# A change to a kernel

A Trainium2 kernel in Tile. Each change is traced through the code before it is run; then its result is given, and at the end why.

## The inputs

From the reference program:

~~~python
D_MODEL = 1024
BATCH = 1
SEQ = 512
DEPTH = 1
DN_HEADS = 8
DN_HEAD_DIM = 128
DN_WIDTH = DN_HEADS * DN_HEAD_DIM
CONV_K = 5
CHUNK = 64
MLA_HEADS = 8
Q_LORA = 512
KV_LORA = 256
NOPE_DIM = 128
ROPE_DIM = 64
V_DIM = 128
QK_DIM = NOPE_DIM + ROPE_DIM
MLA_WIDTH = MLA_HEADS * V_DIM
ROPE_THETA = 10000.0
Q_BLOCK = 128
N_EXPERTS = 16
CAPACITY_FACTOR = 2
D_EXPERT = 1024
N_BRANCHES = 2
N_MOD = 6
EPS = 1e-6
IN_SPLITS = (3 * DN_WIDTH,
             DN_WIDTH,
             2 * DN_HEADS,
             2 * DN_HEADS,
             Q_LORA,
             KV_LORA,
             ROPE_DIM,
             N_BRANCHES * D_MODEL)
N_IN = sum(IN_SPLITS)
kernel_name = 'hybrid_gdn_mla_ec_block'
~~~

The reference program's inputs, by name, type and shape:

~~~text
x: float32 [1, 512, 1024]
c: float32 [1, 1024]
positions: int32 [1, 512]
w_mod: float32 [1, 1024, 6144]
b_mod: float32 [1, 6144]
g_mix: float32 [1, 1024]
w_in: float32 [1, 1024, 7008]
conv_w: float32 [1, 5, 3072]
a_log: float32 [1, 2, 8]
dt_bias: float32 [1, 2, 8]
dn_o_gain: float32 [1, 128]
q_gain: float32 [1, 512]
w_uq: float32 [1, 512, 1536]
kv_gain: float32 [1, 256]
w_ukv: float32 [1, 256, 2048]
w_o_dn: float32 [1, 1024, 1024]
w_o_mla: float32 [1, 1024, 1024]
w_out: float32 [1, 1024, 1024]
g_ffn: float32 [1, 1024]
w_router: float32 [1, 1024, 16]
w_gate: float32 [1, 16, 1024, 1024]
w_up: float32 [1, 16, 1024, 1024]
w_down: float32 [1, 16, 1024, 1024]
g_final: float32 [1024]
~~~

## The kernel

This version passes the check below. Parts that the changes do not touch are left out, as marked.

~~~python
from contextlib import ExitStack
import numpy as np
import concourse.bass as bass
import concourse.tile as tile
from concourse import mybir
from concourse._compat import with_exitstack
F32 = mybir.dt.float32
F32R = mybir.dt.float32r
BF16 = mybir.dt.bfloat16
I32 = mybir.dt.int32
AF = mybir.ActivationFunctionType
OP = mybir.AluOpType
AX = mybir.AxisListType
PSUM = bass.MemoryType.PSUM
DRAM = bass.MemoryType.DRAM
EPS = 1e-6
S = 512
D = 1024
NE = 16
CAP = 64
COL_Z = 3072
COL_B = 4096
COL_CQ = 4128
COL_CKV = 4640
COL_KR = 4896
COL_G = 4960
INV_FREQ = [float.fromhex(s) for s in (
# ... lines 28 to 33 left out
def block_kernel(ctx: ExitStack, tc: tile.TileContext, x, c, positions, w_mod, b_mod, g_mix, w_in, conv_w,
# ... lines 35 to 38 left out
    def tap(name, ap):
        if dbg is not None and name in dbg:
            sp.dma_start(dbg[name], ap)
    regions = []
    def close_all():
        for r in reversed(regions):
            r.close()
    ctx.callback(close_all)
    class Region:
        def __init__(self, name, side="right", space=None, bufs=1):
            kw = {} if space is None else {"space": space}
            if space is None:
                kw["side"] = side
            regions.append(self)
            self.stack = ExitStack()
            self.pool = self.stack.enter_context(tc.tile_pool(name=name, bufs=bufs, reuse_waits="tile", **kw))
        def __call__(self, name, n=512, dt=F32, bufs=1, tag=None, p=128):
            shape = [p] + (list(n) if isinstance(n, (list, tuple)) else [n])
            return self.pool.tile(shape, dt, name=name, bufs=bufs, tag=tag or name)
        def close(self):
            self.stack.close()
# ... lines 60 to 62 left out
    dram = ctx.enter_context(tc.tile_pool(name="scratch", bufs=1, space=DRAM))
    pmm = Region("pmm", space=PSUM)
    def bank(name, bufs=2, reg=None):
        return (reg or pmm)(name if reg else "mm", 512, bufs=bufs)
    def mm(o, lhsT, rhs, start=True, stop=True):
        return pe.matmul(o, lhsT, rhs, start=start, stop=stop)
    def mm3(o, lh, ll, rh, rl, start, stop):
        mm(o, lh, rh, start, False)
        mm(o, lh, rl, False, False)
        mm(o, ll, rh, False, stop)
    def sub(eng, o, a, b):
        eng.tensor_tensor(o, a, b, op=OP.subtract)
    def split(hi, lo, src, eng=None):
        act.activation(hi, src, AF.Copy)
        sub(eng or dve, lo, src, hi.bitcast(F32))
# ... lines 78 to 81 left out
    sil32 = cmx("sil32", [8, 32])
    dve.tensor_copy(sil32, sil_c[:, :, None].to_broadcast([128, 8, 32]))
    jp = cmx("jp", 128, I32)
    pool.iota(jp, pattern=[[1, 128]], base=0, channel_multiplier=-1)
    ident = cst("ident", 128)
    dve.tensor_scalar(ident, jp, 0.0, None, op0=OP.is_equal)
# ... lines 88 to 94 left out
    iot = cst("iot", 64)
    pool.iota(iot, pattern=[[1, 64]], base=1, channel_multiplier=0, allow_small_or_imprecise_dtypes=True)
    rc = cmx("rc", 4)
    vec = cmx("vec", 128)
    vecT = cmx("vecT", 128)
    mod_d = dram.tile([1, 6144], F32, name="mod_d")
    W_BUFS = 4
    lo_eng, lo_n = [0], [3]
    def wload(W, c0, n, kt, kh, by=sp):
        Wr = W.rearrange("(k p) n -> p k n", p=128)
        res = []
        for i in range(0, kt, kh):
            v = wst("wraw", 1024, bufs=W_BUFS)[:, :kh * n].rearrange("p (k n) -> p k n", k=kh)
            by.dma_start(v, Wr[:, i:i + kh, c0:c0 + n])
            res.append(v)
        return res
    def lo_engine():
        lo_eng[0] += 1
        return dve if lo_eng[0] % lo_n[0] == 0 else pool
    def wsplit(raws, n=128, c=0, eng=None):
        hi, lo = wst("wh", 1024, F32R, bufs=2), wst("wl", 1024, F32R, bufs=2)
        kh = raws[0].shape[1]
        kt = kh * len(raws)
        hv = hi[:, :kt * n].rearrange("p (k n) -> p k n", k=kt)
        lv = lo[:, :kt * n].rearrange("p (k n) -> p k n", k=kt)
        eng = eng or lo_engine()
        for i, r in enumerate(raws):
            q = slice(i * kh, (i + 1) * kh)
            split(hv[:, q], lv[:, q], r[:, :, c:c + n], eng)
        return hv, lv
    def acc8(ps, hi, lo, rh, rl, kt=8):
        for k in range(kt):
            mm3(ps, hi[:, k], lo[:, k], rh(k), rl(k), k == 0, k == kt - 1)
# ... lines 128 to 131 left out
    def proj_tiles(cols, W=None, rh=h_hi, rl=h_lo, by=(sp,), to=bank):
        W = w_in[0] if W is None else W
        i = 0
        for c0 in cols:
            raws = wload(W, c0, 256, 8, 4, by[0])
            for s in range(2):
                hi, lo = wsplit(raws, 128, 128 * s)
                ps = to(("pja", "pjb")[i % 2])
                acc8(ps, hi, lo, rh, rl)
                yield i, ps
                i += 1
    def mod_pieces(bb, reg, preg, wbuf):
        ps_m = bank("mod", 1, preg)
        bm = reg("bm", 512)
        for g in range(4):
            act.dma_start(bm[32 * g:32 * g + 32], b_mod[:, (bb * 4 + g) * 512:(bb * 4 + g + 1) * 512].to_broadcast([32, 512]))
        wr = w_mod[0].rearrange("(p j) n -> p j n", j=8)
        for j in range(8):
            for u in range(2):
                w = wbuf()
                sp.dma_start(w, wr[:, j, bb * 2048 + u * 1024:bb * 2048 + u * 1024 + 1024])
                for v in range(2):
                    g = 2 * u + v
                    mm(ps_m[32 * g:32 * g + 32, :], sil32[:, j, :], w[:, 512 * v:512 * v + 512], j == 0, j == 7)
                yield
        dve.tensor_tensor(bm, ps_m, bm, op=OP.add)
        if bb:
            for g in range(4):
                act.dma_start(mod_d[:, (bb * 4 + g) * 512:(bb * 4 + g + 1) * 512], bm[32 * g:32 * g + 1])
        yield bm
    p0 = Region("p0", space=PSUM)
    lat = [bank(f"lat{i}", 1, p0) for i in range(5)]
# ... lines 164 to 189 left out
    for j in range(8):
        p = bank("mm")
        for t in range(4):
            pe.transpose(p[:, 128 * t:128 * (t + 1)], xt[t][:, 128 * j:128 * (j + 1)], ident)
        xT.append(pre(f"xT{j}", 512))
        (dve.tensor_copy if j % 2 else act.copy)(xT[j], p)
    ABc = cmx("ABc", 16)
# ... lines 197 to 225 left out
    def lat_raw(hf, i):
        raw = wst("wraw", 1024, bufs=W_BUFS).rearrange("p (k n) -> p k n", k=4)
        c0 = lat_cols[i]
        sp.dma_start(raw, w_in[0].rearrange("(k p) n -> p k n", p=128)[:, 4 * hf:4 * hf + 4, c0:c0 + 256])
        return raw
    def lat_half(hf, i, raw):
        hi, lo = wsplit([raw], 256, eng=pool if hf == 0 and i != 1 else dve)
        for l, r in ((hi, h_hi), (hi, h_lo), (lo, h_hi)):
            for s in range(2):
                for k in range(4):
                    j, c = 4 * hf + k, slice(128 * s, 128 * s + 128)
                    mm(lat[2 * i + s], l[:, k, c], r(j), j == 0 and l is hi and r is h_hi, j == 7 and l is lo)
    mod_half(0)
    raws = [lat_raw(0, i) for i in range(3)]
    mod_half(1)
    lat.append(bank("lat5", 1, p0))
    pre.close()
    attn_d = dram.tile([8, 128, 512], F32, name="attn_d")
    mp = Region("mla")
    def tmp(name, tag, dt=F32, bufs=2):
        return mp(name, 512, dt, bufs, tag)
    def hl(name, n):
        t = [mp(f"{name}{i}", 1024, F32R) for i in range(n)]
        return [v[:, :512] for v in t], [v[:, 512:] for v in t]
    SC = 192.0 ** -0.5
# ... lines 251 to 254 left out
    fv = mp("ckvf", [4, 512], tag="pt", bufs=2)
    sqk = [tmp("sq", "t0") for _ in range(2)]
    for i in range(2):
        act.activation(sqk[i], lat[i], AF.Square)
# ... lines 259 to 274 left out
        ps = lat[2 + i]
# ... lines 276 to 307 left out
    MAGIC = 12582912.0
    C1, C2 = 6.28125, 0.0019350051879882812
    C3 = 2.0 * np.pi - C1 - C2
    PI = 3.1415925
# ... lines 312 to 328 left out
    def early(name, first):
        return bank("pT", 3, pm) if first else bank(name)
    def rope(ps, first):
        xh, xl, xs = tmp("rx", "t0", F32R), tmp("rl", "t2", F32R, 1), tmp("xs", "t3", F32, 1)
        split(xh, xl, ps)
        pp = early("rope", first)
        mm(pp, perm, xh, True, False)
        mm(pp, perm, xl, False, True)
        dve.tensor_tensor(xs, ps, cosT, op=OP.mult)
        r = tmp("rr", "t1")
        dve.tensor_tensor(r, pp, sinT, op=OP.mult)
        dve.tensor_tensor(r, r, xs, op=OP.add)
        return r
    kr = rope(kr_ps, True)
    tap("kr", kr)
    KH, KL = mp("KH", 512, F32R), mp("KL", 512, F32R)
# ... lines 345 to 395 left out
        ps = bank("qn")
# ... lines 397 to 399 left out
        ps = early("kn", h < 2)
# ... lines 401 to 405 left out
    def stage_b(h):
        qn, kn = st_["qk", h]
        QS = st_["QS", h]
# ... lines 409 to 422 left out
    def stage_c(h):
# ... lines 424 to 426 left out
        def turn(k):
            ps = bank("pT", 3, pm)
            for t in range(4):
                pe.transpose(ps[:, 128 * t:128 * t + 128], pt_[:, t, 128 * k:128 * k + 128], ident)
            pTh, pTl = tmp("pTh", "pTh", F32R), tmp("pTl", "pTl", F32R)
            split(pTh, pTl, ps)
            return pTh, pTl
        ahead = [turn(0)]
        for k in range(4):
            if k < 3:
                ahead.append(turn(k + 1))
            pTh, pTl = ahead[k]
            o = 128 * (h % 4)
# ... lines 440 to 457 left out
    def chunked(v):
        return v.rearrange("p (c n) -> p c n", n=64)
    def permuted(o, i, put):
        ic = chunked(i)
        put(o[:, :, 0], ic[:, 0:4])
        put(o[:, ::-1, 1], ic[:, 4:8])
    halves = lambda v: v.rearrange("p (t c n) -> p t c n", t=4, c=2)
    beta, nbeta, gu, negc, bt = [cmx(n, [2, 4, 8]) for n in ("beta", "nbeta", "gu", "negc", "bt")]
    E = cmx("E", [2, 4, 4, 8])
    ssq_q, ssq_k = cmx("ssq_q", [4, 8]), cmx("ssq_k", [4, 8])
    o_reg = Region("o_reg", "left")
    o_acc = [o_reg(f"o{t}", [8, 128]) for t in range(4)]
    fill = Region("fill", "left")
    kq_d = dram.tile([4, 128, 2048], F32, name="kq_d")
    tok_d = dram.tile([2, 4, 128, 1024], F32, name="tok_d")
    int_d = dram.tile([2, 4, 128, 512], F32, name="int_d")
    nd_d = [dram.tile([128, 1024], F32, name=f"nd{g}") for g in range(2)]
    td_d = [dram.tile([128, 1024], F32, name=f"td{g}") for g in range(2)]
    tt_d = [dram.tile([128, 1024], F32, name=f"tt{g}") for g in range(2)]
    def hview(d, e, h):
        return d[e].rearrange("t p (h n) -> p t h n", h=8)[:, :, h, :]
# ... lines 479 to 482 left out
    dp = Region("prep")
    pp_ = Region("pprep", space=PSUM)
    Mbd, Lbd, Mpk, Spk = [], [], [], []
    for ty in range(2):
        m, l, mk, sk = dp(f"Mbd{ty}", 128), dp(f"Lbd{ty}", 128), dp(f"Mpk{ty}", 64), dp(f"Spk{ty}", 64)
        dve.memset(m, 0.0)
        dve.memset(l, 0.0)
        for cc in range(2):
            q = slice(64 * cc, 64 * cc + 64)
            fwd = cc == ty
            j = jp[q, q]
            dve.tensor_scalar(m[q, q], j, 0.0, None, op0=OP.is_ge if fwd else OP.is_le)
            dve.tensor_scalar(l[q, q], j, 0.0, None, op0=OP.is_lt if fwd else OP.is_gt)
            dve.tensor_scalar(mk[q], j, 0.0, None, op0=OP.is_ge if fwd else OP.is_le)
            dve.tensor_scalar(sk[q], j, 0.0, None, op0=OP.is_gt if fwd else OP.is_lt)
        Mbd.append(m)
        Lbd.append(l)
        Mpk.append(mk)
        Spk.append(sk)
    Ohalf = dp("Ohalf", [2, 128])
    dve.memset(Ohalf, 0.0)
    for cc in range(2):
        dve.memset(Ohalf[64 * cc:64 * cc + 64, cc, :], 1.0)
    def decays():
        al = dp("al", [2, 16])
        for i, v in enumerate((a_log, dt_bias)):
            pool.dma_start(al[:, i, :], bass.AP(tensor=v.tensor, offset=v.offset, ap=[[0, 128], [1, 16]]))
        raw = wload(w_in[0], COL_B, 32, 8, 8)
        bh, bl = wsplit(raw, 32)
        ps = bank("ba")
        acc8(ps[:32], bh, bl, h_hi, h_lo)
        baT = dp("baT", 512, p=32, tag="gM", bufs=2)
        permuted(halves(baT), ps[:32], dve.tensor_copy)
        ps = bank("tok", 1, pp_)
        for t in range(4):
            pe.transpose(ps[:, 32 * t:32 * t + 32], baT[:, 128 * t:128 * t + 128], ident[:32, :32])
        ba = dp("ba", [4, 32])
        dve.tensor_copy(ba, ps[:, :128].rearrange("p (t n) -> p t n", t=4))
        sg = dp("sg", [4, 16])
        act.activation(sg, ba[:, :, 0:16], AF.Sigmoid)
        t_ = [dp(f"sp{i}", [4, 16]) for i in range(5)]
        bc = lambda v: v[:, None, :].to_broadcast([128, 4, 16])
        dve.tensor_tensor(t_[0], ba[:, :, 16:32], bc(al[:, 1, :]), op=OP.add)
        dve.tensor_scalar(t_[1], t_[0], 0.0, None, op0=OP.max)
        dve.tensor_scalar(t_[2], t_[0], 0.0, None, op0=OP.min)
        dve.scalar_tensor_tensor(t_[2], t_[1], -1.0, t_[2], op0=OP.mult, op1=OP.add)
        act.activation(t_[2], t_[2], AF.Exp)
        act.activation(al[:, 0, :], al[:, 0, :], AF.Exp)
        dve.tensor_scalar(t_[3], t_[2], 2.0, None, op0=OP.add)
        dve.reciprocal(t_[3], t_[3])
        dve.tensor_tensor(t_[2], t_[2], t_[3], op=OP.mult)
        dve.tensor_tensor(t_[3], t_[2], t_[2], op=OP.mult)
        dve.tensor_scalar(t_[4], t_[3], 1.0 / 17, 1.0 / 15, op0=OP.mult, op1=OP.add)
        for n in (13, 11, 9, 7, 5, 3, 1):
            dve.tensor_tensor(t_[4], t_[4], t_[3], op=OP.mult)
            dve.tensor_scalar(t_[4], t_[4], 1.0 / n, None, op0=OP.add)
        dve.tensor_tensor(t_[4], t_[4], t_[2], op=OP.mult)
        dve.scalar_tensor_tensor(t_[4], t_[4], 2.0, t_[1], op0=OP.mult, op1=OP.add)
        dve.scalar_tensor_tensor(t_[4], t_[4], -1.0, bc(al[:, 0, :]), op0=OP.mult, op1=OP.mult)
        for ty in range(2):
            for cc in range(2):
                q = slice(64 * cc, 64 * cc + 64)
                d = ty ^ cc
                dve.tensor_copy(beta[q, ty], sg[q, :, 8 * d:8 * d + 8])
                dve.tensor_copy(gu[q, ty], t_[4][q, :, 8 * d:8 * d + 8])
        ps = bank("tok", 1, pp_)
        for ty in range(2):
            for i, w in enumerate((Mbd[ty], Lbd[ty], Ohalf[:, 0, :], Ohalf[:, 1, :])):
                mm(ps[:, 128 * ty + 32 * i:128 * ty + 32 * i + 32], w, gu[:, ty].rearrange("p t h -> p (t h)"))
        act.activation(E.rearrange("p y k t h -> p (y k t h)"), ps[:, :256], AF.Exp)
        dve.tensor_scalar(negc, E[:, :, 0], -1.0, None, op0=OP.mult)
    wm = Region("wm")
    mod_g = mod_pieces(1, wm, pp_, lambda: wm("wm", 1024, bufs=2))
    z_d = dram.tile([8, 128, 512], F32, name="z_d")
    sg_d = dram.tile([16, 128, 512], F32, name="sg_d")
    fill_q = [sp]
    def filler():
        for c0, n, fn, dst in ((COL_Z, 1024, AF.Silu, z_d), (COL_G, 2048, AF.Sigmoid, sg_d)):
            for i, ps in proj_tiles(range(c0, c0 + n, 256), by=fill_q):
                zz = fill("zz", 512, bufs=2)
                act.activation(zz, ps, fn)
                act.dma_start(dst[i], zz)
                yield
    fill_g = filler()
    kq = [dp(f"kq{h}", [4, 4, 64]) for h in range(8)]
    kf, qf = [v[:, :, 0:4:3] for v in kq], [v[:, :, 1:3] for v in kq]
    def conv(ps, ft, sl):
        cv = dp("cv", 512, bufs=2)
        w = lambda d: vecT[:, 24 * d + ft:24 * d + ft + 1]
        act.activation(cv, ps, AF.Copy, scale=w(2))
        for d in (0, 1, 3, 4):
            s = d - 2
            if s < 0:
                dve.scalar_tensor_tensor(cv[:, -s:], ps[:, :512 + s], w(d), cv[:, -s:], op0=OP.mult, op1=OP.add)
            else:
                dve.scalar_tensor_tensor(cv[:, :512 - s], ps[:, s:], w(d), cv[:, :512 - s], op0=OP.mult, op1=OP.add)
        permuted(sl, cv, lambda o, i: act.activation(o, i, AF.Silu))
    def to_tok(src, e, h, scale=None):
        ps = bank("tok", 1, pp_)
        for t in range(4):
            pe.transpose(ps[:, 128 * t:128 * t + 128], src[:, 128 * t:128 * t + 128], ident)
        tk = dp("tk", 512, bufs=2)
        if scale is None:
            act.activation(tk, ps, AF.Copy)
        else:
            for t in range(4):
                act.activation(tk[:, 128 * t:128 * t + 128], ps[:, 128 * t:128 * t + 128], AF.Copy, scale=scale[:, t:t + 1])
        act.dma_start(hview(tok_d, e, h), tk.rearrange("p (t n) -> p t n", t=4))
        tap(f"tok{e}_{h}", tk)
    for e, base, feat in ((0, 8, kf), (1, 0, qf)):
        for h, ps in proj_tiles(range(128 * base, 128 * base + 1024, 256)):
            f = feat[h]
            if e == 0:
                kc = dp("kc", 512, bufs=1)
                f = halves(kc)
            conv(ps, base + h, f)
            if e == 0:
                pool.tensor_copy(feat[h], f)
            for _ in range(2):
                next(mod_g, None)
            sq = dp("sq", 512, bufs=4)
            act.activation(halves(sq), f, AF.Square)
            if h % 4 == 0:
                sqs = []
            sqs.append(sq)
            if e:
                sp.dma_start(kq_d.rearrange("t p (h n) -> p t h n", h=8)[:, :, h, :], kq[h].rearrange("p t s n -> p t (s n)"))
            if e == 0:
                to_tok(kc, 0, h)
                if h == 5:
                    decays()
            if h % 4 < 3:
                continue
            ss = bank("pja", 1, pp_)
            for i in range(4):
                mm(ss[32 * i:32 * i + 32, :], ones[:, :32], sqs[i])
            rn = dp("rn", 512)
            act.activation(rn, ss, AF.Copy)
            ps = bank("tok", 1, pp_)
            for t in range(4):
                pe.transpose(ps[:, 128 * t:128 * t + 128], rn[:, 128 * t:128 * t + 128], ident)
            dve.tensor_copy((ssq_q if e else ssq_k)[:, :, h - 3:h + 1], ps.rearrange("p (t h n) -> p t h n", t=4, h=4)[:, :, :, 0])
        if e == 0:
            rk2 = dp("rk2", [4, 8])
            dve.tensor_scalar(ssq_k, ssq_k, EPS, None, op0=OP.add)
            dve.reciprocal(rk2, ssq_k)
            act.activation(ssq_k, ssq_k, AF.Sqrt)
            for ty in range(2):
                dve.tensor_tensor(beta[:, ty], beta[:, ty], rk2, op=OP.mult)
            dve.tensor_scalar(nbeta, beta, -1.0, None, op0=OP.mult)
            dve.tensor_tensor(bt, beta, E[:, :, 1], op=OP.mult)
    b64 = lambda v: v[:, :, None].to_broadcast([128, 8, 64])
    bh8 = lambda v: v[:, None, :].to_broadcast([128, 8, 64])
    h8 = lambda v: v.rearrange("p (h n) -> p h n", h=8)
    def blocks(ty):
        for d in range(2):
            cc = d ^ ty
            for b in range(2):
                for th in range(2):
                    yield 64 * d + 32 * b + 16 * th, 64 * cc + 32 * b, th, 32 * b
    lanes_ap = lambda td, l0, n=16: td[l0:l0 + n, :].rearrange("l (j i) -> j l i", j=32)
    FT, FV = 0, 1
    for t in range(4):
        Dt = []
        for ty in range(2):
            gM = dp("gM", 512, bufs=2)
            pool.tensor_tensor(h8(gM), bh8(Mpk[ty]), b64(gu[:, ty, t]), op=OP.mult)
            psd = bank("pjb", 1, pp_)
            mm(psd, Lbd[ty], gM)
            Dx, Di = dp("Dx", 512, bufs=4), dp("Di", 512, bufs=4)
            act.activation(Dx, psd, AF.Exp)
            pool.tensor_tensor(h8(Di), h8(Dx), bh8(Mpk[ty]), op=OP.mult)
            dve.tensor_tensor(h8(Dx), h8(Dx), bh8(Spk[ty]), op=OP.mult)
            dve.tensor_tensor(h8(Dx), h8(Dx), b64(nbeta[:, ty, t]), op=OP.mult)
            Dt.append((Dx, Di))
        tt = slice(128 * t, 128 * t + 128)
        for g in range(2):
            pv = bank("gkq", 2, pp_).rearrange("p (h e n) -> p h e n", h=4, e=2)
            hs = slice(4 * g, 4 * g + 4)
            for h in range(4):
                for cc in range(2):
                    q = slice(64 * cc, 64 * cc + 64)
                    mm(pv[q, h], kf[4 * g + h][:, t, cc], kq[4 * g + h][:, t, 2 * cc:2 * cc + 2][:, ::1 - 2 * cc])
            for e in range(2):
                for ty in range(2):
                    D_ = h8(Dt[ty][e])
                    dst = nAv(ty, t) if e == 0 else D_
                    dve.tensor_tensor(dst[:, hs], pv[:, :, e], D_[:, hs], op=OP.mult)
        for ty in range(2):
            act.dma_start(int_d[ty, t], Dt[ty][1])
        for _ in range(FT):
            next(fill_g)
    def inverses(ty):
        nl, pr, T = lan("nl", 1024), lan("pr", 1024), lan("lanT", 1024)
        for l0, r0, th, c0 in blocks(ty):
            sp.dma_start(lanes_ap(nd_d[ty], l0),
                         nA[ty][th][r0:r0 + 32].rearrange("p (th n) -> p th n", n=64)[:, :, c0:c0 + 32])
        sp.dma_start(pr, nd_d[ty])
        dve.tensor_copy(nl[0:64], pr[0:64])
        dve.tensor_copy(nl[64:128], pr[64:128][:, ::-1])
        pool.memset(T, 0.0)
        pool.memset(T[:, 0:1024:33], 1.0)
        sq3 = lambda v: v.rearrange("p (a b) -> p a b", a=32)
        T3, n3 = sq3(T), sq3(nl)
        for i in range(1, 32):
            pv = pr[:, :i * i].rearrange("p (a b) -> p a b", a=i)
            nb = n3[:, 0:i, i][:, None, :].to_broadcast([128, i, i])
            dve.tensor_tensor(pv, T3[:, 0:i, 0:i], nb, op=OP.mult)
            dve.tensor_reduce(T3[:, 0:i, i], pv, axis=AX.X, op=OP.add)
        To, Tt = pr, nl
        dve.tensor_copy(To[0:64], T[0:64])
        dve.tensor_copy(To[64:128], T[64:128][:, ::-1])
        dve.tensor_copy(sq3(Tt)[0:64], T3[0:64].rearrange("p a b -> p b a"))
        dve.tensor_copy(sq3(Tt)[64:128], T3[64:128].rearrange("p a b -> p b a")[:, ::-1, ::-1])
        sp.dma_start(td_d[ty], To)
        sp.dma_start(tt_d[ty], Tt)
    inverses(0)
    lo_n[0] = 6
    for h, ps in proj_tiles(range(2048, 3072, 256), to=lambda n: bank(n, 1, pp_)):
        sl = dp("sq", 512, bufs=4)
        for _ in range(0):
            next(mod_g, None)
        conv(ps, 16 + h, halves(sl))
        to_tok(sl, 1, h, ssq_k[:, :, h])
        for _ in range(FV):
            next(fill_g)
    pp_.close()
    wm.close()
    dp.close()
    if stop <= 1.5:
        return
    fill_q[0], lo_n[0] = act, 2
    dp = Region("steps")
    ps_ = Region("psteps", space=PSUM)
    Sst = dp("Sst", [8, 2, 128])
    h8 = lambda v: v.rearrange("p (h n) -> p h n", h=8)
    v4 = lambda v: v.rearrange("p (h n) -> p h n", h=4)
    W = {}
    def level(s):
        ty, t = (0, s) if s < 4 else (1, 7 - s)
        corner = []
        for cc in range(2):
            b = 0 if cc == ty else 1
            corner.append((64 * cc + 32 * b, 64 * cc + 32 * (1 - b), 32 * (1 - b)))
        if s in (0, 4):
            W["TtC"] = dp("TtC", [4, 8, 32])
            for d in range(2):
                for b in range(2):
                    l0, r0 = 64 * d + 32 * b, 64 * (d ^ ty) + 32 * b
                    sp.dma_start(W["TtC"][r0:r0 + 32].rearrange("p t h n -> p (t h) n"), lanes_ap(tt_d[ty], l0, 32))
            for n, k in (("Tbd", 2), ("ibd", 2), ("Mb", 1), ("Qb", 1)):
                W[n] = []
                for i in range(k):
                    z = dp(n, 1024, bufs=k)
                    pool.memset(z, 0.0)
                    W[n].append(h8(z))
        Tbd, ibd, Mb, Qb, TtC = W["Tbd"][s % 2], W["ibd"][s % 2], W["Mb"][0], W["Qb"][0], W["TtC"]
        kq_ = dp("kq", [8, 2, 128]) if s else None
        ktok = dp("ktok", [8, 128], bufs=2)
        vtok = dp("vtok", [8, 128], bufs=2)
        for d in range(2):
            for b in range(2):
                l0, r0 = 64 * d + 32 * b + 8 * t, 64 * (d ^ ty) + 32 * b
                q = slice(r0, r0 + 32)
                sp.dma_start(Tbd[q, :, q], lanes_ap(td_d[ty], l0, 8))
        sp.dma_start(vtok, h8(tok_d[1, t]))
        if s:
            sp.dma_start(kq_, kq_d[t].rearrange("p (h c n) -> p h c n", h=8, c=2))
        sp.dma_start(ktok, h8(tok_d[0, t]))
        for cc in range(2):
            q = slice(64 * cc, 64 * cc + 64)
            sp.dma_start(ibd[q, :, q], h8(int_d[ty, t])[q])
        for rs_, rd, cl in corner:
            pool.tensor_copy(Mb[rs_:rs_ + 32, :, rd:rd + 32], nAv(ty, t)[rs_:rs_ + 32, :, cl:cl + 32])
        ev = lambda v, o: v.rearrange("p (a o) n -> p o a n", o=2)[:, o]
        def corners(lhs, rhs, row, put):
            ps = bank("I", 1, ps_)[:, :128].rearrange("p (a n) -> p a n", a=4)
            rows = [row(c) for c in corner]
            place = rows, [r for r in (0, 32, 64, 96) if r not in rows]
            for a in range(4):
                for o in range(2):
                    for c, r in zip(corner, place[o]):
                        mm(ps[r:r + 32, a], lhs(2 * a + o, c), rhs(2 * a + o, c))
            for o in range(2):
                for c, r in zip(corner, place[o]):
                    act.activation(put(c, o), ps[r:r + 32], AF.Copy)
        corners(lambda h, c: Mb[:, h, c[1]:c[1] + 32], lambda h, c: TtC[:, t, h, :], lambda c: c[1],
                lambda c, o: ev(Qb, o)[c[1]:c[1] + 32, :, c[0]:c[0] + 32])
        corners(lambda h, c: Qb[:, h, c[0]:c[0] + 32], lambda h, c: Tbd[:, h, c[1]:c[1] + 32], lambda c: c[0],
                lambda c, o: ev(Tbd, o)[c[0]:c[0] + 32, :, c[1]:c[1] + 32])
        return ty, t, kq_, ktok, vtok, Tbd, ibd
    def step(s, L):
        ty, t, kq_, ktok, vtok, Tbd, ibd = L
        dirs = (ty, 1 - ty)
        col = lambda v, h: v[:, ty, t, h:h + 1]
        Qs = {}
        if s:
            for g in range(2):
                pK, pQ = [v4(bank(n, 1, ps_)) for n in "YQ"]
                Qs[g] = o_acc[t][:, 4 * g:4 * g + 4, :] if s < 4 else dp("Qs", [4, 128], bufs=2)
                for e, o in enumerate((pK, pQ)):
                    for h in range(4):
                        for cc in range(2):
                            c = 64 * (e ^ cc)
                            mm(o[64 * cc:64 * cc + 64, h, :], kq_[:, 4 * g + h, cc, c:c + 64], Sst[:, 4 * g + h, dirs[cc], :])
                for h in range(4):
                    hd = 4 * g + h
                    dve.scalar_tensor_tensor(vtok[:, hd, :], pK[:, h, :], col(negc, hd), vtok[:, hd, :], op0=OP.mult, op1=OP.add)
                for h in range(4):
                    act.activation(Qs[g][:, h, :], pQ[:, h, :], AF.Copy, scale=col(E[:, :, 0], 4 * g + h))
        if 0 < s < 7:
            dec = E[:, ty, 2:4, t, :].rearrange("p d h -> p h d")[:, :, ::1 - 2 * ty]
            for h in range(0, 8, 4):
                pool.tensor_tensor(Sst[:, h:h + 4], Sst[:, h:h + 4], dec[:, h:h + 4, :, None].to_broadcast([128, 4, 2, 128]), op=OP.mult)
        vns = []
        for g in range(2):
            hs = slice(4 * g, 4 * g + 4)
            pV = v4(bank("V", 1, ps_))
            for h in range(4):
                mm(pV[:, h, :], Tbd[:, 4 * g + h, :], vtok[:, 4 * g + h, :])
            if s < 7:
                v_ = vtok[:, hs, :]
                dve.tensor_tensor(v_, pV, bt[:, ty, t, hs][:, :, None].to_broadcast([128, 4, 128]), op=OP.mult)
            vn = dp("vn", [4, 128], bufs=2)
            for h in range(4):
                act.activation(vn[:, h, :], pV[:, h, :], AF.Copy, scale=col(beta, 4 * g + h))
            vns.append(vn)
        for g in range(2):
            if s < 7:
                pS = [v4(bank("S", 2, ps_)) for _ in range(2)]
                for h in range(4):
                    for cc in range(2):
                        q = slice(64 * cc, 64 * cc + 64)
                        mm(pS[cc][:, h, :], ktok[q, 4 * g + h, :], vtok[q, 4 * g + h, :])
                for cc in range(2):
                    o = Sst[:, 4 * g:4 * g + 4, dirs[cc], :]
                    if s == 0:
                        act.activation(o, pS[cc], AF.Copy)
                    else:
                        dve.tensor_tensor(o, o, pS[cc], op=OP.add)
        for g in range(2):
            pI = v4(bank("I", 1, ps_))
            for h in range(4):
                mm(pI[:, h, :], ibd[:, 4 * g + h, :], vns[g][:, h, :])
            oo = o_acc[t][:, 4 * g:4 * g + 4, :]
            if s == 0:
                act.activation(oo, pI, AF.Copy)
            elif s < 4:
                dve.tensor_tensor(oo, pI, oo, op=OP.add)
            else:
                dve.tensor_tensor(Qs[g], pI, Qs[g], op=OP.add)
                pool.tensor_tensor(oo, oo, Qs[g], op=OP.add)
    L = level(0)
    for s in range(8):
        if s == 2:
            inverses(1)
        Ln = level(s + 1) if s < 7 else None
        step(s, L)
        L = Ln
    for t in range(4):
        tap(f"o{t}", o_acc[t])
    for _ in fill_g:
        pass
    ps_.close()
    dp.close()
    lan.close()
    nAr.close()
    hTr.close()
    fill.close()
    if stop <= 2:
        return
    NB, NO = 17, 10
    exw = [Region(f"exw{b}") for b in range(3)]
    EQ = {}
    def ring(n, w, dt=F32):
        return exw[n % NB]("exw", 2048, dt)[:, :w]
    last = [(0, 256), (256, 256), (512, 256), (768, 128), (896, 128)]
    def order():
        q = [(m, 0, k) for k in range(4) for m in range(2)]
        for e in range(1, NE - 1):
            q += [(m, e - (m == 2), k) for m in (0, 2, 1) for k in range(4)]
        q += [(m, NE - 1, k) for m in range(2) for k in range(4)]
        return q + [(2, NE - 2, k) for k in range(4)] + [(2, NE - 1, k) for k in range(len(last))]
    parts = order()
    def load_quarters(n0, n1):
        for n in range(n0, n1):
            m, e, k = parts[n]
            W = (w_gate, w_up, w_down)[m][0, e].rearrange("(p j) n -> p j n", j=8)
            src = W[:, :, last[k][0]:sum(last[k])] if m == 2 and e == NE - 1 else W[:, 2 * k:2 * k + 2]
            EQ[parts[n]] = ring(n, src.shape[1] * src.shape[2]).rearrange("p (j n) -> p j n", j=src.shape[1])
            sp.dma_start(EQ[parts[n]], src)
    def quarter(*part):
        if part not in EQ:
            n = parts.index(part)
            load_quarters(n, n + 1)
        return EQ.pop(part)
    x1r = Region("x1r")
    xa = x1r("xa", [4, 1024])
    x1_tile = lambda t, name: xa[:, t]
    rt = Region("route")
    mgr = Region("mgr")
    ymr = Region("ymr")
    dp = Region("mix")
    px = Region("pmix", space=PSUM)
    def hl8(reg, name):
        return [reg(f"{name}{j}", 1024, F32R) for j in range(8)]
    def tmp(name, bufs=2):
        return dp(name, 512, bufs=bufs)
    am = hl8(mgr, "am")
    for j in range(8):
        a_ = tmp("a_", 3)
        sp.dma_start(a_, attn_d[j])
        split(am[j][:, :512], am[j][:, 512:], a_)
    ssq = dp("ssq", [4, 8])
    for t in range(4):
        for h in range(8):
            sq = dp("sqo", 128, bufs=2)
            if t:
                dve.scalar_tensor_tensor(sq, o_acc[t][:, h, :], 1.0, o_acc[t][:, h, :], op0=OP.mult, op1=OP.mult, accum_out=ssq[:, t, h:h + 1])
            else:
                act.activation(sq, o_acc[t][:, h, :], AF.Square, accum_out=ssq[:, t, h:h + 1])
    dve.tensor_scalar(ssq, ssq, 1.0 / 128, EPS * EPS * 128, op0=OP.mult, op1=OP.add)
    dve.scalar_tensor_tensor(ssq, ssq_q, EPS * 128, ssq, op0=OP.mult, op1=OP.add)
    act.activation(ssq, ssq, AF.Sqrt)
    dve.reciprocal(ssq, ssq)
    for t in range(4):
        dve.tensor_tensor(o_acc[t], o_acc[t], ssq[:, t, :][:, :, None].to_broadcast([128, 8, 128]), op=OP.mult)
    oz = []
    for h in range(8):
        ps = bank("oT", 2, px)
        for t in range(4):
            pe.transpose(ps[:, 128 * t:128 * t + 128], o_acc[t][:, h, :], ident)
        zz = tmp("zo")
        oz.append(dp(f"oz{h}", 1024, F32R))
        sp.dma_start(zz, z_d[h])
        pc, zc = chunked(ps), chunked(zz)
        for a, b in ((pc[:, 0:8:2], zc[:, 0:4]), (pc[:, 1:8:2][:, ::-1], zc[:, 4:8])):
            dve.scalar_tensor_tensor(b, a, vecT[:, 126:127], b, op0=OP.mult, op1=OP.mult)
        split(oz[h][:, :512], oz[h][:, 512:], zz)
        tap(f"oz{h}", zz)
    o_reg.close()
    def mod_last():
        acc = [x1_tile(2 + i, f"macc{i}") for i in range(2)]
        wr = w_mod[0].rearrange("(p j) n -> p j n", j=8)
        for i, v in enumerate(acc):
            for j in range(8):
                w = x1_tile(j % 2, "mw")
                sp.dma_start(w, wr[:, j, 4096 + 1024 * i:4096 + 1024 * (i + 1)])
                s_ = sil_c[:, j:j + 1]
                if j == 0:
                    dve.tensor_scalar(v, w, s_, None, op0=OP.mult)
                elif j in ():
                    act.activation(w, w, AF.Copy, scale=s_)
                    pool.tensor_tensor(v, v, w, op=OP.add)
                else:
                    dve.scalar_tensor_tensor(v, w, s_, v, op0=OP.mult, op1=OP.add)
                yield
        bm = dp("bm", 512, tag="zo", bufs=2)
        for g in range(4):
            sp.dma_start(bm[32 * g:32 * g + 1], b_mod[:, 4096 + 512 * g:4608 + 512 * g])
        ps = bank("oT", 2, px)
        for g in range(4):
            mm(ps[32 * g:32 * g + 32], ones[:, :32], acc[g // 2][:, 512 * (g % 2):512 * (g % 2) + 512])
        for g in range(4):
            r = slice(32 * g, 32 * g + 1)
            dve.tensor_tensor(bm[r], ps[r], bm[r], op=OP.add)
            sp.dma_start(mod_d[:, 4096 + 512 * g:4608 + 512 * g], bm[r])
        yield
    mod_m = mod_last()
    mla_y = []
    for i, ps in proj_tiles(range(0, 1024, 256), w_o_mla[0], lambda k: am[k][:, :512], lambda k: am[k][:, 512:]):
        sg = tmp("sg", 3)
        sp.dma_start(sg, sg_d[8 + i])
# ... lines 956 to 958 left out
        dve.tensor_tensor(y, ps, sg, op=OP.mult)
        mla_y.append(y)
        for _ in range(1 + i % 2):
            next(mod_m, None)
    load_quarters(0, 3)
    mg = hl8(mgr, "am")
    def w_raw(kp, cs, raw):
        raw = raw.rearrange("p (k n) -> p k n", k=2)
        sp.dma_start(raw, w_out[0].rearrange("(k p) n -> p k n", p=128)[:, 2 * kp:2 * kp + 2, cs])
        return raw
    def w_split(j, raw):
        hl = ymr("W", 1024, F32R, tag=f"ym{j}") if j < 4 else dp(f"W{j}", 1024, F32R)
        split(hl[:, :512], hl[:, 512:], raw[:, j % 2], pool if j % 3 == 1 else dve)
        Wt.append(hl)
    raws, Wt = [], []
    for i, ps in proj_tiles(range(0, 1024, 256), w_o_dn[0], lambda k: oz[k][:, :512], lambda k: oz[k][:, 512:]):
        sg = tmp("sg", 3)
        sp.dma_start(sg, sg_d[i])
        dve.tensor_tensor(sg, ps, sg, op=OP.mult)
# ... lines 978 to 980 left out
        for _ in range(1 + i % 2):
            next(mod_m, None)
        if 2 <= i < 6:
            raws.append(w_raw(i - 2, slice(0, 512), x1_tile(i - 2, f"raw{i}")))
        if i in (5, 6):
            w_split(i - 5, raws[0])
# ... lines 987 to 992 left out
    dp = Region("outp")
# ... lines 994 to 997 left out
    gt1 = dp("gt1", 1024)
    sp.dma_start(gt1, mod_d[:, 2048:3072].to_broadcast([128, 1024]))
    for t in range(4):
        sp.dma_start(x1[t], x[0, 128 * t:128 * t + 128, :])
# ... lines 1002 to 1020 left out
        def __init__(self, w):
            self.w = w
            self.hk = dp("hk", [8, 128], bufs=2)
            self.lg = bank("lg", 2, px)
        def half(self, hf, src):
            ps = bank("h2T", 2, px)
            for k in range(4):
                pe.transpose(ps[:, 128 * k:128 * k + 128], src(4 * hf + k), ident)
            hk = self.hk[:, 4 * hf:4 * hf + 4, :]
            act.copy(hk, ps.rearrange("p (k n) -> p k n", k=4))
            self.mms(hf)
        def mms(self, hf):
            for k in range(4):
                j = 4 * hf + k
                mm(self.lg[32 * k:32 * k + 32, :128], self.w[:, j, :], self.hk[:, j, :], hf == 0, hf == 1)
        def sum(self):
            lT = dp("lT", 128)
            act.copy(lT, self.lg[:, :128])
            mm(self.lg[:, 128:144], lT, fold)
            return self.lg[:, 128:144]
# ... lines 1041 to 1062 left out
    def largest(t, src):
        for r in range(8):
            m8 = top[t][:, 8 * r:8 * r + 8]
            dve.max(m8, src)
            yield
            if r < 7:
                dve.match_replace(ck[t], m8, src, -1.0)
                src = ck[t]
            yield
    def larger(o, t, u):
        dve.tensor_tensor(o, top[t], top[u][:, ::-1], op=OP.max)
    def more(n):
        for _ in range(n):
            next(two, None)
    L = {}
    for nb in range(2):
        cs = slice(512 * nb, 512 * nb + 512)
        if nb:
            Wt = []
            for kp in range(4):
                raw = w_raw(kp, cs, rw("raw", 1024, bufs=3))
                (pool if kp < 2 else dve).tensor_tensor(raw, raw, gt1[:, None, cs].to_broadcast([128, 2, 512]), op=OP.mult)
                w_split(2 * kp, raw)
                w_split(2 * kp + 1, raw)
            rw.close()
            exw.append(Region(f"exw{NO}", "left"))
            load_quarters(3, NO + 1)
        for t in range(4):
            tk = slice(128 * t, 128 * t + 128)
            if nb == 0 and t == 2:
# ... lines 1093 to 1097 left out
                lc = Logits(wr)
                act.copy(lc.hk, shk[:, 0:8][:, :, None].to_broadcast([128, 8, 128]))
            if nb == 0 and t == 3:
                lc.mms(0)
                lc.mms(1)
                dve.tensor_copy(c16, lc.sum())
                pool.tensor_tensor(wg_[:, :, 0:16], wr[:, :, 0:16], shk[:, 8:16][:, :, None].to_broadcast([128, 8, 16]), op=OP.mult)
            if nb:
                L[t] = Logits(wg_)
# ... lines 1107 to 1122 left out
            if nb:
# ... lines 1124 to 1139 left out
                if t < 2:
                    for _ in largest(t, pa):
                        pass
                if t == 1:
                    larger(ck[2][:, 0:64], 0, 1)
                tap(f"x1_{t}", x1[t])
    for _ in largest(3, pa):
# ... lines 1147 to 1162 left out
    def spread(v, q):
        c = slice(512 * q, 512 * q + 512)
        ps = bank("mm")
        mm(ps, ones[0:1, :], v[0:1, c])
        act.activation(v[:, c], ps, AF.Copy)
# ... lines 1168 to 1174 left out
    pth = bank("mm")
    pe.transpose(pth[:, :16], thr16.to_broadcast([16, 128]), ident[:16, :16])
    b4 = lambda v: v[:, None, :].to_broadcast([128, 4, 16])
    slt = wk_("slt", [4, 16])
    sel, eq = [wk_(n, [4, 16], BF16) for n in ("sel", "eq")]
    dve.tensor_tensor(sel, aff, b4(pth[:, :16]), op=OP.is_gt)
    dve.tensor_tensor(eq, aff, b4(pth[:, :16]), op=OP.is_equal)
    def counts(v, w=None):
        flat = lambda u: u.rearrange("p t e -> p (t e)")
        terms = [(slice(0, 64), upto, flat(v))]
        terms += [(slice(16 * t + 16, 64), ones_b, v[:, t, :][:, None, :].to_broadcast([128, 3 - t, 16])) for t in range(3)]
        if w is not None:
            terms += [(slice(0, 64), ones_b, w[:, t, :][:, None, :].to_broadcast([128, 4, 16])) for t in range(4)]
        ps = bank("mm")
        for i, (c, l, r) in enumerate(terms):
            mm(ps[:, c], l, r, i == 0, i == len(terms) - 1)
        return ps[:, :64].rearrange("p (t e) -> p t e", t=4)
# ... lines 1192 to 1196 left out
    def halves_of(j):
        xh, xl = wk_("xh", [4, 128], F32R, bufs=2), wk_("xl", [4, 128], F32R, bufs=2)
        act.activation(xh, xs[:, j], AF.Copy)
        sub(pool, xl, xs[:, j], xh.bitcast(F32))
        return xh, xl
    def group(g):
        o = wk_("OG", [4, 4, 64], F32R)
        e4 = slt[:, :, 4 * g:4 * g + 4][:, :, :, None].to_broadcast([128, 4, 4, 64])
        for h in (slice(0, 2), slice(2, 4)):
            dve.tensor_tensor(o[:, h], iot[:, None, None, :].to_broadcast([128, 2, 4, 64]), e4[:, h], op=OP.is_equal)
        XE[g] = {}
        OG[g] = o
    def gather(g, j0, n):
        ps = bank("mm")
# ... lines 1211 to 1227 left out
    def onehot(i):
        return [OG[i // 2].bitcast(F32)[:, t, 2 * (i % 2):2 * (i % 2) + 2].rearrange("p e c -> p (e c)") for t in range(4)]
    def gates(i):
        oh = onehot(i)
        ps = bank("mm")
        for t in range(4):
            mm(ps[:, :2], oh[t], aff[:, t, 2 * i:2 * i + 2], t == 0, t == 3)
        for s in range(2):
            for q in range(2):
                dve.tensor_copy(gate[64 * q:64 * q + 64, 2 * i + s:2 * i + s + 1], ps[64 * s:64 * s + 64, s:s + 1])
    def rows(i):
        ps = bank("mm")
        for t in range(4):
            pe.transpose(ps[:, 128 * t:128 * t + 128], onehot(i)[t], ident)
        OHT[i] = wk_("OHT", 512, F32R)
        act.activation(OHT[i], ps, AF.Copy)
# ... lines 1244 to 1253 left out
    def scatter_mms(i, yb, c0, w):
        def add(h, ps):
            c = ya[:, 2 * h:2 * h + 2, c0:c0 + w]
            return lambda: dve.tensor_tensor(c, ps[:, :2 * w].rearrange("p (t n) -> p t n", t=2), c, op=OP.add)
        adds = []
        for h in range(2):
            ps = bank("sc", 2, pe_)
            for t in range(2):
                tk, o = slice(256 * h + 128 * t, 256 * h + 128 * t + 128), ps[:, w * t:w * t + w]
                mm(o, OHT[i][:, tk], yb[:, :w], True, False)
                mm(o, OHT[i][:, tk], yb[:, w:2 * w], False, True)
            adds.append(add(h, ps))
        return adds
    def scatter(i, ye):
        halves_ = []
        for c in range(0, D, 512):
            yh, yl = wk_("yh", 512, F32R, bufs=2, tag="xh"), wk_("yl", 512, F32R, bufs=2, tag="xl")
            split(yh, yl, ye[:, c:c + 512])
            halves_.append((c, yh, yl))
        for c, yh, yl in halves_:
            for t in range(4):
# ... lines 1275 to 1278 left out
                dve.tensor_tensor(y[t][:, c:c + 512], ps, y[t][:, c:c + 512], op=OP.add)
                yield
    yb = []
    ssq = wk_("ssq3", [4, 5])
    ya, y = xa, x1
    hid, SG, hT_ = {}, {}, {}
    def products(m, e, of=range(4)):
        s_ = slice(64 * (e % 4), 64 * (e % 4) + 64)
        if (m, e) not in hid:
            hid[m, e] = bank(("wg", "wu")[m], 1, pe_)
        for hf in of:
            w = quarter(m, e, hf)
            for j in range(2 * hf, 2 * hf + 2):
                for q in range(2):
                    done = mm(hid[m, e][64 * q:64 * q + 64, :], XE[e // 4][j // 2][:, j % 2, s_],
                              w[:, j % 2].rearrange("p (a h b) -> p h a b", h=2, b=4)[:, q], j == 0, j == 7)
        return done
    def activated(e):
        SG[e] = wk_("sg_", 512)
        act.activation(SG[e], hid.pop((0, e)), AF.Silu)
        dve.scalar_tensor_tensor(SG[e], hid.pop((1, e)), gate[:, e:e + 1], SG[e], op0=OP.mult, op1=OP.mult)
    def turned(e):
        ps = bank("hTp", 1, pe_)
        for q in range(4):
            pe.transpose(ps[:, 128 * q:128 * q + 128], SG[e].rearrange("p (a b) -> p b a", b=4)[:, q, :], ident)
        hT_[e] = late[:, 0:512] if e == NE - 2 else wk_("sg_", 512)
        act.activation(hT_[e], ps, AF.Copy)
    def turned_(e):
        yield
        turned(e)
        yield
    def lhid(e):
        return lambda j: hT_[e][:, 128 * (j % 4) + 64 * (j // 4):128 * (j % 4) + 64 * (j // 4) + 64]
    def down(e, between=()):
        between = iter(between)
        o_, lh, ps = slice(64 * (e % 2), 64 * (e % 2) + 64), lhid(e), bank("dnp", 1, pe_)
        for hf in range(4):
            w = quarter(2, e, hf)
            for j in range(2 * hf, 2 * hf + 2):
                for q in range(2):
                    done = mm(ps[64 * q:64 * q + 64, :], lh(j), w[:, j % 2, 512 * q:512 * q + 512], j == 0, j == 7)
            next(between, None)
        if e == 0:
            with tc.issue_after(done.ins):
                spread(gt2, 0)
                spread(gt2, 1)
# ... lines 1325 to 1327 left out
    for n in range(8):
        m, hf = n % 2, n // 2
        if m == 0 and hf:
            with tc.issue_after(done.ins):
                gather(0, 2 * hf, 2)
        done = products(m, 0, [hf])
    gates(0)
    pe_order = ctx.enter_context(ExitStack())
    pe_order.enter_context(tc.manual_schedule(engines={pe.engine}))
    for e in range(NE - 1):
# ... lines 1338 to 1343 left out
        for k in range(4):
            products(0, e + 1, [k])
            next(between, None)
            if k == 2:
                turned(e)
# ... lines 1349 to 1352 left out
        for _ in between:
            pass
        if e % 2 == 0:
            rows(i)
# ... lines 1357 to 1371 left out
    def square(c, t, on):
        v = y[t][:, last[c][0]:sum(last[c])]
        j, q = ring(12 * NE + 1 + t, last[c][1]), ssq[:, t, c:c + 1]
        if on is dve:
            dve.scalar_tensor_tensor(j, v, 1.0, v, op0=OP.mult, op1=OP.mult, accum_out=q)
        else:
            act.activation(j, v, AF.Square, accum_out=q)
    def summed(c):
        cs = slice(last[c][0], sum(last[c]))
        for t in range(4):
            square(c, t, dve if t >= (4, 4, 3, 2, 2)[c] else act)
            if c < len(last) - 1:
                pool.tensor_tensor(y[t][:, cs], y[t][:, cs], gfin[:, cs], op=OP.mult)
    adds = []
    load_quarters(parts.index((2, e, 0)), len(parts))
    sp.dma_start(gfin, g_final.rearrange("(o n) -> o n", o=1).to_broadcast([128, 1024]))
    for c, (c0, w) in enumerate(last + [(D, 0)]):
        if w:
# ... lines 1390 to 1400 left out
        if w:
            yb.append(wk_("yb", 512, F32R, bufs=2, tag="xl" if c % 2 else "xh"))
            n = slice(c0, c0 + w)
            act.activation(yb[c][:, :w], ye[:, n], AF.Copy)
# ... lines 1405 to 1427 left out
_INS = ['x', 'c', 'positions', 'w_mod', 'b_mod', 'g_mix', 'w_in', 'conv_w', 'a_log', 'dt_bias', 'dn_o_gain',
        'q_gain', 'w_uq', 'kv_gain', 'w_ukv', 'w_o_dn', 'w_o_mla', 'w_out', 'g_ffn', 'w_router', 'w_gate',
        'w_up', 'w_down', 'g_final']
def rope_consts():
    rc = np.zeros((128, 4), np.float32)
    rc[:, 0] = np.tile(np.array(INV_FREQ, np.float32), 4)
    rc[:, 1] = np.tile(np.repeat(np.array([-1.0, 1.0], np.float32), 32), 2)
    return rc
def kernel(**inputs):
# ... lines 1437 to 1440 left out
    for name in _INS:
        a = np.ascontiguousarray(inputs[name])
        arrays[f"in_{name}_dram"] = a
        args.append(nc.dram_tensor(f"in_{name}_dram", a.shape, mybir.dt.from_np(a.dtype), kind="ExternalInput").ap())
    rc = rope_consts()
    arrays["in_rope_c_dram"] = rc
    args.append(nc.dram_tensor("in_rope_c_dram", rc.shape, F32, kind="ExternalInput").ap())
    args.append(nc.dram_tensor("out_0_dram", (1, S, D), F32, kind="ExternalOutput").ap())
    with tile.TileContext(nc) as tc:
        block_kernel(tc, *args)
    r = run_bass_kernel_spmd(nc, [arrays], core_ids=[0])
    return r.results[0]["out_0_dram"]
~~~

## The check

Each version is built for the chip and then run in the instruction-level simulator with its race detector on. The run must end, and the outputs must be finite and agree with the reference within bounds. A version can fail by a data race, a semaphore race, a deadlock, NaN or inf, wrong values, a read of memory that it has not written, or a refusal by the build. The simulator fills memory that was never written with NaN and refuses most reads of bytes that still belong to an earlier tile. Tile gives a tile its slot at its first write; tiles of one tag take their slots in the order in which the code first writes them, while other ready work may be reordered; a deadlock over slots is found when the kernel is built.

## Change 1, to the kernel above

~~~diff
--- before.py
+++ after.py
@@ -589,7 +589,14 @@
                 act.activation(tk[:, 128 * t:128 * t + 128], ps[:, 128 * t:128 * t + 128], AF.Copy, scale=scale[:, t:t + 1])
         act.dma_start(hview(tok_d, e, h), tk.rearrange("p (t n) -> p t n", t=4))
         tap(f"tok{e}_{h}", tk)
-    for e, base, feat in ((0, 8, kf), (1, 0, qf)):
+    vals = []
+    for h, ps in proj_tiles(range(2048, 3072, 256)):
+        vals.append(dp("val", 512, bufs=4, tag=("Dx", "Di")[h % 2]))
+        conv(ps, 16 + h, halves(vals[h]))
+        next(mod_g, None)
+        if h == 5:
+            decays()
+    for e, base, feat in ((1, 0, qf), (0, 8, kf)):
         for h, ps in proj_tiles(range(128 * base, 128 * base + 1024, 256)):
             f = feat[h]
             if e == 0:
@@ -598,19 +605,15 @@
             conv(ps, base + h, f)
             if e == 0:
                 pool.tensor_copy(feat[h], f)
-            for _ in range(2):
-                next(mod_g, None)
+            next(mod_g, None)
             sq = dp("sq", 512, bufs=4)
             act.activation(halves(sq), f, AF.Square)
             if h % 4 == 0:
                 sqs = []
             sqs.append(sq)
-            if e:
+            if e == 0:
                 sp.dma_start(kq_d.rearrange("t p (h n) -> p t h n", h=8)[:, :, h, :], kq[h].rearrange("p t s n -> p t (s n)"))
-            if e == 0:
                 to_tok(kc, 0, h)
-                if h == 5:
-                    decays()
             if h % 4 < 3:
                 continue
             ss = bank("pja", 1, pp_)
@@ -641,7 +644,9 @@
                 for th in range(2):
                     yield 64 * d + 32 * b + 16 * th, 64 * cc + 32 * b, th, 32 * b
     lanes_ap = lambda td, l0, n=16: td[l0:l0 + n, :].rearrange("l (j i) -> j l i", j=32)
-    FT, FV = 0, 1
+    FT = 1
+    for h in range(8):
+        to_tok(vals[h], 1, h, ssq_k[:, :, h])
     for t in range(4):
         Dt = []
         for ty in range(2):
@@ -689,6 +694,7 @@
             nb = n3[:, 0:i, i][:, None, :].to_broadcast([128, i, i])
             dve.tensor_tensor(pv, T3[:, 0:i, 0:i], nb, op=OP.mult)
             dve.tensor_reduce(T3[:, 0:i, i], pv, axis=AX.X, op=OP.add)
+            yield i
         To, Tt = pr, nl
         dve.tensor_copy(To[0:64], T[0:64])
         dve.tensor_copy(To[64:128], T[64:128][:, ::-1])
@@ -696,22 +702,13 @@
         dve.tensor_copy(sq3(Tt)[64:128], T3[64:128].rearrange("p a b -> p b a")[:, ::-1, ::-1])
         sp.dma_start(td_d[ty], To)
         sp.dma_start(tt_d[ty], Tt)
-    inverses(0)
-    lo_n[0] = 6
-    for h, ps in proj_tiles(range(2048, 3072, 256), to=lambda n: bank(n, 1, pp_)):
-        sl = dp("sq", 512, bufs=4)
-        for _ in range(0):
-            next(mod_g, None)
-        conv(ps, 16 + h, halves(sl))
-        to_tok(sl, 1, h, ssq_k[:, :, h])
-        for _ in range(FV):
-            next(fill_g)
+        yield 32
     pp_.close()
     wm.close()
     dp.close()
     if stop <= 1.5:
         return
-    fill_q[0], lo_n[0] = act, 2
+    lo_n[0] = 1000
     dp = Region("steps")
     ps_ = Region("psteps", space=PSUM)
     Sst = dp("Sst", [8, 2, 128])
@@ -802,11 +799,14 @@
                 mm(pV[:, h, :], Tbd[:, 4 * g + h, :], vtok[:, 4 * g + h, :])
             if s < 7:
                 v_ = vtok[:, hs, :]
-                dve.tensor_tensor(v_, pV, bt[:, ty, t, hs][:, :, None].to_broadcast([128, 4, 128]), op=OP.mult)
+                done = dve.tensor_tensor(v_, pV, bt[:, ty, t, hs][:, :, None].to_broadcast([128, 4, 128]), op=OP.mult)
             vn = dp("vn", [4, 128], bufs=2)
             for h in range(4):
                 act.activation(vn[:, h, :], pV[:, h, :], AF.Copy, scale=col(beta, 4 * g + h))
             vns.append(vn)
+            if s < 3:
+                with tc.issue_after(done.ins):
+                    upto_i(INV[s][g])
         for g in range(2):
             if s < 7:
                 pS = [v4(bank("S", 2, ps_)) for _ in range(2)]
@@ -832,10 +832,17 @@
             else:
                 dve.tensor_tensor(Qs[g], pI, Qs[g], op=OP.add)
                 pool.tensor_tensor(oo, oo, Qs[g], op=OP.add)
+    for _ in inverses(0):
+        pass
+    for _ in range(10):
+        next(fill_g)
+    fill_q[0], lo_n[0] = act, 2
+    INV, inv = ((10, 16), (20, 23), (28, 32)), inverses(1)
+    def upto_i(n):
+        while next(inv) < n:
+            pass
     L = level(0)
     for s in range(8):
-        if s == 2:
-            inverses(1)
         Ln = level(s + 1) if s < 7 else None
         step(s, L)
         L = Ln
~~~

### Trace

1. The diff, hunk by hunk.
 - Hunk 1: a new value projection loop over columns 2048–3071 fills eight `val` tiles under tags `Dx` and `Di` (`bufs=4` each). It runs `decays()` at `h == 5` and advances `mod_g` once per head. The feature loop order becomes q, then k.
 - Hunk 2: one `mod_g` advance per head instead of two. The `kq_d` store moves to the `e == 0` pass, and `decays()` leaves it.
 - Hunk 3: `FT = 1`, `FV` removed, eight `to_tok(vals[h], 1, h, ...)` calls before the `t` loop.
 - Hunks 4 and 5: `inverses` becomes a generator yielding 1..31 and then 32. The old value loop goes, and `lo_n[0] = 1000` comes in.
 - Hunk 6: `done` is recorded and `upto_i(INV[s][g])` runs under `tc.issue_after` for `s < 3`.
 - Hunk 7: inverse 0 and ten filler items run before `level(0)`. `INV`, `inv` and `upto_i` are defined, and the `s == 2` call is removed.

2. Slots for `val`. Heads 0, 2, 4, 6 take tag `Dx` and heads 1, 3, 5, 7 take `Di`, four tiles each against `bufs=4`. Each is `[128,512]` F32, 2048 bytes, the same as the later `Dx`/`Di` tiles, so region `prep` does not grow. Would the fifth writer of `Dx`, in the `t` loop, wait on a reader traced after it? The last readers of `vals` are the transposes in `for h in range(8): to_tok(vals[h], 1, h, ssq_k[:, :, h])`, which stands before `for t in range(4)`. Nothing in those transposes needs a `Dx` tile, so there is no cycle.

3. Content of `val`. `conv` writes through `halves(vals[h])`, shape `[128,4,2,64]`. `permuted` puts chunks 0–3 in half 0 and chunks 4–7 reversed in half 1, covering all 512 columns. `to_tok` reads `src[:, 128 * t:...]` as a flat tile, as it did with `sl`. Every byte is written before it is read, and the weight index `16 + h` is kept.

4. PSUM in this phase. `proj_tiles` without `to` calls `bank("pja")`, which has no region and so takes the two-bank `mm` tag of `pmm`. Region `pprep` has mod 1, tok 1, pja 1, pjb 1, gkq 2 = 6. With `mm` that makes 8 banks, all that exist. The value loop's projections no longer ask for pp_ banks; `ss` still uses `pja` and `psd` uses `pjb`.

5. `decays()` at value head 5. It reads `h_hi`, `h_lo`, `Mbd`, `Lbd`, `Ohalf` and `ident`, all written above it. Head 5 is `s = 1` of its column pair, so both splits of those `raws` are already traced when `wload` asks for another `wraw`. Its `bank("ba")` takes an `mm` slot after `conv` has traced its last read of head 5's bank. It holds no slot that its own successor needs.

6. Consumers of `decays`. `beta`, `gu`, `negc` and `E` now exist before the feature loops. After the k pass come `beta * rk2`, then `nbeta`, then `bt = beta * E[:, :, 1]`. The same values are multiplied in the same order, once each.

7. Order q, then k. For `e == 1`, `f = qf[h]` is written into slots 1:3 of `kq[h]`. For `e == 0`, `pool.tensor_copy(feat[h], f)` fills slots 0 and 3. Does the moved DMA read half-empty tiles? At `h = 0`, q was written in the earlier pass and k a few lines above `if e == 0: sp.dma_start(kq_d...)`. The same holds at `h = 7`. Leaving the store under `e` would have read unwritten slots; the condition was flipped with the order.

8. Norms. `sqs` resets at `h % 4 == 0` and holds four `sq` tiles against `bufs=4`. `(ssq_q if e else ssq_k)` goes by `e`, not by position. `ssq_k` gets its Sqrt in the `if e == 0` block, which now ends the last pass. The value `to_tok` calls follow it, so their scale is the finished root, as before.

9. `mod_g` count. Eight `j` by two `u` gives 16 yields; the 17th `next` does the add into `bm` and the `mod_d` stores. The new code makes 8 + 8 + 8 = 24 calls, more than 17. The stores are therefore traced before `wm.close()` and `pp_.close()`.

10. Filler. It has 8 + 16 = 24 items. Formerly 8 came in the value loop and 16 at the end; now there are 4 from `FT`, 10 before `level(0)` and 10 in `for _ in fill_g`. All of `z_d` and `sg_d` are written. `by[0]` is looked up at each `wload`, so the first 14 items load on sp and the rest on act, the latter by `fill_q[0] = act`. Counter 1000 only sends the low-half subtraction to pool, whose operands are SBUF tiles.

11. Inverse 0. The call is consumed by `for _ in inverses(0): pass`, so the body does run. It reads `nA[0]`, finished by the `t` loop, and uses `lan` tiles, not `dp`. `lan.close()` comes after the steps. `level(0)` then reads `td_d[0]` and `tt_d[0]`, both stored by the generator before yield 32; Tile orders a DRAM tile's write and read. The opening of `lan` is among left-out lines, but `inverses(1)` already used it while `steps` was open, so that peak is old.

12. Inverse 1 by hand. At `s=0, g=0`, `upto_i(10)` consumes yields 1..10; `g=1` reaches 16. At `s=1` it reaches 20 and 23. At `s=2`, `g=0` reaches 28; `g=1` takes 29, 30, 31, then 32, and `32 < 32` stops the loop. No StopIteration occurs. The tail that stores `td_d[1]` and `tt_d[1]` runs before yield 32.

13. First reader of inverse 1. `level(4)` is called at loop `s = 3`, before `step(3)` but after `step(2)`. It loads `TtC` from `tt_d[1]` and `Tbd` from `td_d[1]`. Might these reads be traced before the stores? `level(3)`, called at `s = 2`, uses `ty = 0`, so the first `ty = 1` reads follow the stores.

14. `issue_after(done.ins)`. `done` is the DVE multiply into `v_`, assigned whenever `s < 7`, and the block runs only for `s < 3`. The edges go from later DVE instructions to an earlier one. Does `done` depend on inverse 1? It needs `pV`, `bt` and `vtok` of `ty = 0`; none comes from `inv`. The sp and pool instructions in the block get no edge, so there is no cycle. Between yields DVE may run step work on other tiles; `T`, `pr` and `nl` belong to inverse 1 alone and keep their read/write dependencies.

15. `lan` tiles at `bufs=1`. Inverse 1's `nl`, `pr` and `lanT` need inverse 0's to be released. Their last accesses are the copies and the `td_d[0]`/`tt_d[0]` DMAs, all traced before and waiting on nothing later. `nAr` and `hTr` close after the loop, so `nA[1]` survives the partial runs.

16. Names. `INV`, `inv` and `upto_i` are bound before the first `step`. `done` is local to `step`. `h8` is redefined with the same meaning, and `blocks` and `lanes_ap` stay bound.

17. Steps PSUM: I, Y, Q, V at 1 each and S at 2 make 6, plus `mm` 2, so 8 banks. Splitting inverse 1 adds no PSUM use.

18. Weighing. No fault is found. The riskiest new access is the read of `td_d[1]`/`tt_d[1]` in `level(4)` against the spread-out generator, closed by `INV[2][1] = 32` reached in `step(2)`. The next is the `kq_d` store, closed by its move to the k pass. What remains is how the scheduler treats the new edges and slot sharing. The forecast is that the version passes.

Verdict before the run: it passes the check (chance of passing: 90 in 100).

### Result

The version passed the check.

## Why change 1 passed

A near version produced NaN or inf:

~~~text
NonfiniteError: mod_d_92 has 1024 nan elements, 100%
~~~

From that version to this one:

~~~diff
--- before.py
+++ after.py
@@ -594,6 +594,5 @@
         vals.append(dp("val", 512, bufs=4, tag=("Dx", "Di")[h % 2]))
         conv(ps, 16 + h, halves(vals[h]))
-        for _ in range(2):
-            next(mod_g, None)
+        next(mod_g, None)
         if h == 5:
             decays()
@@ -607,4 +606,5 @@
             if e == 0:
                 pool.tensor_copy(feat[h], f)
+            next(mod_g, None)
             sq = dp("sq", 512, bufs=4)
             act.activation(halves(sq), f, AF.Square)
~~~

The place most easily broken is the pacing of `mod_g`. In `mod_pieces(1, ...)` the loops `for j in range(8)` and `for u in range(2)` reach the inner `yield` 16 times. Only the 17th `next` resumes past them, adds `ps_m` to `bm` and issues the `mod_d` stores for columns 2048 to 4095.

The near version advanced twice per value head and nowhere in the feature loops: 8 x 2 = 16 calls. The generator stopped one short, and no error follows, since a generator that is left unfinished raises nothing; the default in `next(mod_g, None)` silences only the calls made after it has ended. Those stores were never issued. The later `sp.dma_start(gt1, mod_d[:, 2048:3072].to_broadcast([128, 1024]))` reads exactly 1024 columns, which fits "mod_d_92 has 1024 nan elements, 100%"; the message does not name the reader, so that pair is likely.

The passing version calls once per value head and once per head in the q and k passes: 8 + 16 = 24. The 17th call falls at head 0 of the k pass, before `wm.close()` and `pp_.close()`. The rule, that a generator's tail runs only if it is advanced past its last loop yield, comes from the code; that the simulator fills memory that was never written with NaN is the checker's stated behaviour. A chip would load whatever those bytes held (not run).

The trace in hindsight. The forecast was right. Step 9 decided it: 16 yields, a 17th `next` for the add and stores, 24 calls; the recount agrees. Steps 11 and 15 rested in part on left-out lines: the opening of `lan` is not printed, and the count of one buffer follows from the default in `Region.__call__` only if `lan` is a `Region`. The pass settles, for the build and simulator, the doubts about `lan` slots and about the edges from `tc.issue_after(done.ins)` that step 18 left open. Step 18 named the `td_d[1]`/`tt_d[1]` reads as the riskiest; the near version's run shows the `mod_g` count had the smaller-looking but real trap.

To carry over. When calls that advance a work generator are moved or their number per trip is changed, count the total calls against its loop yields plus one for the tail that stores the result, since a shortfall raises no error, with or without the default in `next(g, None)`.
